# A change to a kernel

A Trainium2 kernel in raw Bass. Each change is traced through the code before it is run; then its result is given, and at the end why.

## The inputs

From the reference program:

~~~python
D_MODEL = 1024
BATCH = 1
SEQ = 256
DEPTH = 2
BRANCH_W = 512
N_BRANCH = 3
GM_GROUPS = 4
GM_GROUP_W = BRANCH_W // GM_GROUPS
GM_CHUNK = 128
RET_HEADS = 4
RET_HD = BRANCH_W // RET_HEADS
RET_CHUNK = 128
ROPE_BASE = 10000.0
GDN_HEADS = 4
GDN_HD = BRANCH_W // GDN_HEADS
GDN_CHUNK = 64
CONV_K = 3
EPS = 1e-6
IN_SPLITS = (BRANCH_W,) * 3 + (BRANCH_W,) * 4 + (BRANCH_W,) * 4 + (GDN_HEADS,) * 4
IN_COLS = sum(IN_SPLITS)
IN_OFFSETS = tuple(int(o) for o in np.cumsum(IN_SPLITS)[:-1])
F32 = jnp.float32
N_HYB = (DEPTH + 1) // 2
N_REC = DEPTH // 2
NORM_EPS = 1e-6
CONV_K_2 = 4
D_FF = 2816
D_SSM = D_MODEL
SSM_HEAD_DIM = 64
SSM_HEADS = D_SSM // SSM_HEAD_DIM
SSM_GROUPS = 2
SSM_STATE = 128
SSM_CONV_DIM = D_SSM + 2 * SSM_GROUPS * SSM_STATE
SSD_CHUNK = 128
FOX_HEAD_DIM = 128
FOX_HEADS = 8
D_FOX = FOX_HEADS * FOX_HEAD_DIM
Q_BLOCK = 128
HYB_IN = D_SSM + SSM_CONV_DIM + SSM_HEADS + 3 * D_FOX + FOX_HEADS
D_RNN = D_MODEL
RNN_BLOCKS = 8
RG_LRU_C = 8.0
def setup_inputs(seed=0):
    out = dict(first_inputs(seed))
    for name, value in second_inputs(seed + 1).items():
        if name != "x":
            out[name + "_2"] = value
    return out
def setup_inputs(seed=0):
    import zlib
    import numpy as np
    out = dict(_drawn_inputs(seed))
    spreads = {}
    factors = {'gm_ln_b': 6.426, 'rec_b_a_2': 30.761, 'rec_b_x_2': 8.0}
    for name, (base, spread) in spreads.items():
        noise = np.random.default_rng([zlib.crc32(name.encode()), seed]).standard_normal(out[name].shape)
        drawn = base * np.exp(spread * noise) if base else spread * noise
        out[name] = __import__('jax').numpy.asarray(drawn.astype(out[name].dtype))
    for name, factor in factors.items():
        out[name] = (out[name] * factor).astype(out[name].dtype)
    return out
~~~

## The kernel

This version passes the check below. Parts that the changes do not touch are left out, as marked.

~~~python
from contextlib import ExitStack
import concourse.bass as bass
from concourse import mybir
import numpy as np
F32 = mybir.dt.float32
F32R = mybir.dt.float32r
I32 = mybir.dt.int32
ALU = mybir.AluOpType
ACT = mybir.ActivationFunctionType
AX = mybir.AxisListType
P = 128
S = 256
M = S // P
D = 1024
DEPTH = 2
BW = 512
NH = 4
HD = 128
# ... lines 19 to 26 stand in the diff
               ("gu", 0), ("gv", 1), ("gz", 2))
FF_WIDTHS = (512,) * 5 + (256,)
# ... lines 29 to 33 left out
def pack_block(matrix, col, width, short_first=False):
    out, row = [], 0
    for kc in units_of(matrix.shape[0], width, short_first):
        u = np.zeros((P, UNIT), np.float32)
        part = matrix[row:row + kc * P, col:col + width].reshape(kc, P, width).transpose(1, 0, 2)
        u[:, :kc * width] = part.reshape(P, kc * width)
        out.append(u)
        row += kc * P
    return out
# ... lines 43 to 50 left out
def pack_weights(a):
    out = []
    for l in range(DEPTH):
        for _, b in W_IN_STAGES:
            out += pack_block(a["w_in"][l], 512 * b, 512)
        for part, n in (("w_gate", 0), ("w_gate", 1), ("w_branch_out", 0), ("w_branch_out", 1), ("w_gate", 2),
                        ("w_branch_out", 2)):
# ... lines 58 to 63 left out
    for _, col, n in HYB_SPLIT:
        for b in range(n):
            out += pack_block(a["hyb_w_in_2"][0], col + 512 * b, 512)
    for part in (a["hyb_w_out_2"][0][D:], a["hyb_w_out_2"][0][:D]):
        for b in range(2):
            out += pack_block(part, 512 * b, 512)
    out += pack_ffn(a["ffn_w_in_2"][0, 1], a["ffn_w_out_2"][0, 1])
# ... lines 71 to 78 stand in the diff
    return np.asarray(v, np.float32).reshape(-1, P).T
def rows(v):
# ... lines 81 to 109 left out
        parts = {
            "small_w": chunked(a["w_in"][l][:, 11 * 512:]), "norm_g": cols(a["norm_g"][l]),
            "conv": np.concatenate([cols(a["gdn_conv_w"][l, k]) for k in range(3)], 1),
            "dtb": rows(a["gdn_dt_bias"][l]), "a_log": rows(a["gdn_a_log"][l]),
            "ret_g": cols(a["ret_norm_g"][l]), "gdn_g": cols(a["gdn_norm_g"][l]),
            "b_s": np.asarray(a["gm_b_s"][l]).T, "decay": rows(a["ret_decay_logit"][l]),
# ... lines 116 to 120 left out
    parts = {
        "small_w": chunked(np.concatenate([w[:, 2560:2576], w[:, 5648:5656]], 1)),
        "g0": cols(g[0, 0]), "g2": cols(g[0, 2]), "g4": cols(g[0, 4]),
        "conv": np.concatenate([cols(a["ssm_conv_w_2"][0, k]) for k in range(4)], 1),
        "conv_b": cols(a["ssm_conv_b_2"][0]), "dtb": rows(a["ssm_dt_bias_2"][0]),
        "a_log": rows(a["ssm_a_log_2"][0]), "d": rows(a["ssm_d_2"][0]), "norm_g": cols(a["ssm_norm_g_2"][0]),
# ... lines 127 to 130 left out
    parts = {
        "g0": cols(g[1, 0]), "g2": cols(g[1, 2]), "g4": cols(g[1, 4]),
        "conv": np.concatenate([cols(a["rec_conv_w_2"][0, k]) for k in range(4)], 1),
        "conv_b": cols(a["rec_conv_b_2"][0]), "b_a": cols(a["rec_b_a_2"][0]), "b_x": cols(a["rec_b_x_2"][0]),
        "lam": cols(a["rec_lambda_2"][0]),
    }
# ... lines 137 to 148 left out
CONST_NAMES = ("ident", "up64", "lo64", "same64", "half0", "half1", "up128", "ones", "neg_causal")
# ... lines 150 to 180 left out
    def wait(self, name, k=1):
        self.seen[name] = self.seen.get(name, 0) + k
        self.eng.wait_ge(self.sems[name], self.seen[name])
    def sig(self, ins, name):
        ins.then_inc(self.sems[name], 1)
        self.wait(name)
    def step(self, ins):
        self.sig(ins, self.own)
class Stream:
    def __init__(self):
        self.split = self.used = self.block = 0
        self.evacs = {"evac_act": 0, "evac_dve": 0}
        self.history = []
def program(nc, x_in, weights, params, wide, token_mix, gate_mix, const, dist, out):
    NU = weights.shape[0]
    with ExitStack() as ctx:
# ... lines 197 to 203 stand in the diff
            "gram_done", "gt_done", "h_ready", "ident_landed", "inv_scaled", "inv_t", "inv_tm", "inv_x",
            "inv_y", "inv_yt", "kv_done", "lam_ready", "lin_done", "logits_read", "logits_ready", "low_ready",
            "low_t", "low_t_read", "mask_arg", "mask_ready", "mix_done", "mix_landed", "o_ready", "o_sq",
            "ot_ready", "out_landed", "out_read", "ov_done", "params_landed", "params_used", "probs_ready",
            "probs_t", "probs_t_read", "product_sq", "qk_done", "qk_ready", "qs_done", "r_ready", "rec_out",
            "rope_done", "row_done", "rs_ready", "rv_ready", "sc_masked", "sc_ready", "small_done",
            "small_read", "small_w_high", "small_w_low", "split_high", "split_low", "sq_done", "sq_free",
            "sq_ready", "ssd_decay", "ssd_done", "ssd_mask", "state_ready", "state_scaled", "sv_done",
            "sd_ready", "sb_ready", "rs_sd", "rs_var", "tile_done", "tr_done", "tr_high", "tr_low", "u_ready", "u_sqrt", "unit_used", "uw_done", "v_ready", "vd_ready",
# ... lines 213 to 222 stand in the diff
        hTl = sb("hTl", [P, KF, S], F32R)
        x = sb("x", [P, M, D])
        xn = sb("xn", [P, M * D])
        cst = sb("cst", [P, const.shape[1]])
# ... lines 227 to 231 left out
        pg = ctx.enter_context(nc.psum_tensor("pg", [P, 4, 512], F32))
        ps = ctx.enter_context(nc.psum_tensor("ps", [P, 4, 512], F32))
        C = {n: cst[:, i * P:(i + 1) * P] for i, n in enumerate(CONST_NAMES)}
        at = len(CONST_NAMES) * P
# ... lines 236 to 239 left out
        ident = C["ident"]
        def V(off, n=1024):
            return arena[:, off:off + n]
# ... lines 243 to 248 left out
        def rp(name):
            return par[:, RP[name][0]:RP[name][1]]
        def over(ap, n):
            return ap.unsqueeze(2).broadcast_to([ap.shape[0], ap.shape[1], n])
        def blocks(ap):
            return ap.rearrange("p (j m f) -> p j m f", m=M, f=CHUNK)
        def half(i):
            return slice(i * CHUNK, (i + 1) * CHUNK)
# ... lines 257 to 261 left out
        SS, RS, SS4, SX4 = sm[:, 0:2], sm[:, 2:4], sm[:, 4:8], sm[:, 940:944]
        SB, SBH, SD, VH = sm[:, 948:950], sm[:, 950:952], sm[:, 952:954], sm[:, 954:956]
        RECIP, TERM, JUNK = sm[:, 956:958], sm[:, 958:960], sm[:, 960:961]
# ... lines 265 to 276 left out
        EGL = sm[:, 176:208]
        EGS = sm[:, 208:224]
# ... lines 279 to 281 left out
        LAM, E8, TMP8 = sm[:, 336:344], sm[:, 8:16], sm[:, 16:24]
# ... lines 283 to 287 left out
        SAB, SG, SCUM = sm[:, 40:88], sm[:, 88:136], sm[:, 136:184]
# ... lines 289 to 291 left out
        NMAX, RSUM = sm[:, 600:616], sm[:, 616:632]
# ... lines 293 to 301 left out
        def spare(t, at, n=4):
# ... lines 303 to 314 left out
        HYB_BLOCKS = [b for v in (FOX_Q, FOX_K, FOX_V, HYB_Z) for b in column_halves(v, ACT.Copy)]
        HYB_BANK = 1
        def fox_probs(h):
# ... lines 318 to 323 stand in the diff
        DIST, MASKS, LN_GAINS, TOKEN_MIX = spare(plainh, 8), V(12288, 2048), V(8192), V(9216, 512)
        X_AT = KF - KD
        MERGED_AT = 12
        EARLY = range(X_AT // 2)
# ... lines 328 to 333 left out
        block = ctx.enter_context(nc.Block())
        @block.tensor
        def _(pe):
# ... lines 337 to 349 left out
                        pe.wait_ge(sem["split_low"], st.used + 1)
# ... lines 351 to 356 left out
                        last.then_inc(sem["unit_used"], 1)
# ... lines 358 to 368 left out
                    pe.wait_ge(sem["tr_low"], need)
                    groups["waited"] = need
            def products(pair, slot, w, i, ch, m, start, stop):
                low_parts_of(ch, m)
                return split_product(pg[:, 2 * pair + m, 0:w], hTh[:, ch, tile(m)], hTl[:, ch, tile(m)],
                                     wh[:, slot, i * w:(i + 1) * w], wl[:, slot, i * w:(i + 1) * w], start, stop)
# ... lines 375 to 380 left out
                            pe.wait_ge(sem["split_low"], first + u + 1)
# ... lines 382 to 388 left out
                                last.then_inc(sem["unit_used"], 1)
# ... lines 390 to 410 left out
                        pe.wait_ge(sem["split_low"], st.used + 1)
# ... lines 412 to 415 left out
                                last.then_inc(sem["unit_used"], 1)
# ... lines 417 to 423 left out
                        tile_after_tile(pair, w, units[-2:], not plain, True, tail, 1, "tile_done", early)
# ... lines 425 to 443 left out
            def first_tile(dst):
                def between(n):
                    if n in (5, 6):
                        c.wait("x_ready")
                        tile_groups(0, dst, n - 5)
                return between
# ... lines 450 to 453 left out
                        pe.wait_ge(sem["tr_low"], n - 3)
# ... lines 455 to 465 left out
                        pe.wait_ge(sem["tr_low"], n - 3)
# ... lines 467 to 479 left out
                    pe.wait_ge(sem["tr_low"], groups["made"])
# ... lines 481 to 497 left out
                    pe.wait_ge(sem["evac_act"], st.evacs["evac_act"] - 2 + t)
# ... lines 499 to 506 left out
                    last.then_inc(sem["conv_tr"], 1)
# ... lines 508 to 521 left out
                    last.then_inc(sem["back_tr"], 1)
# ... lines 523 to 534 left out
                pe.wait_ge(sem["const_landed"], 16)
# ... lines 536 to 658 left out
                pe.wait_ge(sem["tr_low"], groups["made"])
# ... lines 660 to 685 left out
                pe.wait_ge(sem["mix_landed"], 16 * (l + 1))
# ... lines 687 to 719 left out
                        pe.wait_ge(sem["evac_dve"], st.evacs["evac_dve"] - 1)
                        transpose_groups(hid, [g for g in EARLY if g // 2 == j - 1], 0)
                def late():
                    pe.wait_ge(sem["evac_dve"], hidden_done)
# ... lines 724 to 732 left out
                pe.wait_ge(sem["evac_act"], st.evacs["evac_act"])
# ... lines 734 to 742 left out
                    last.then_inc(sem["conv_tr"], 1)
# ... lines 744 to 752 left out
                last.then_inc(sem["back_tr"], 1)
# ... lines 754 to 805 left out
                pe.wait_ge(sem["evac_act"], st.evacs["evac_act"])
# ... lines 807 to 840 left out
                                first_tile(X_AT), 1, "tile_done")
# ... lines 842 to 848 left out
                    pe.wait_ge(sem["split_low"], st.used + 1)
# ... lines 850 to 854 left out
                    last.then_inc(sem["unit_used"], 1)
# ... lines 856 to 879 left out
            def fox_values(h, v):
# ... lines 881 to 885 left out
                pe.matmul(ps[:, 3, P:2 * P], pT[:, P:2 * P], v[:, 0, h, :], start=True, stop=False)
# ... lines 887 to 927 stand in the diff
                    features_of_x()
# ... lines 929 to 938 left out
        def _(act):
            c = Counter(act, sem, "act_step")
            st = Stream()
            def pump(to):
# ... lines 943 to 952 stand in the diff
                    st.used += len(units_of(rows_, w))
                    pump(st.used + 2)
                    if by == "evac_act":
                        act.wait_ge(sem["unit_used"], st.used)
                        read(i, 2 * (st.block % 2), w).then_inc(sem["evac_act"], 1)
                    st.evacs[by] += 1
                    st.block += 1
                pump(st.used + 3)
            prepared, plan = [0], []
            def plan_blocks(blocks):
                prepared[0] = 0
                plan[:] = blocks
            def prepare(n):
                before = prepared[0] // 4
                prepared[0] += n
                st.used += prepared[0] // 4 - before
                pump(st.used + 2)
                if prepared[0] // KD > before // 2:
                    first, second, f = plan[before // 2]
                    act.wait_ge(sem["unit_used"], st.used - (prepared[0] // 4) % 2)
                    pair = 2 * (st.block % 2)
                    c.step(act.activation(first, pg[:, pair, :], f, scale=RS[:, 0:1]))
                    act.activation(second, pg[:, pair + 1, :], f, scale=RS[:, 1:2])\
                       .then_inc(sem["evac_act"], 1)
                    st.evacs["evac_act"] += 1
                    st.block += 1
# ... lines 979 to 992 left out
                    last.then_inc(sem["tr_high"], 1)
# ... lines 994 to 1004 left out
                        last.then_inc(sem["x_squares"], 1)
# ... lines 1006 to 1016 left out
                def read(i, pair, w):
                    d3 = rawp[i].rearrange("p (m d) -> p m d", m=M)
                    return read_pair(d3, pair, ACT.Copy)
# ... lines 1020 to 1028 left out
                    act.activation(cvp[t], cvp[t], ACT.Silu).then_inc(sem["conv_act"], 1)
# ... lines 1030 to 1045 left out
                last.then_inc(sem["back_read"], 1)
# ... lines 1047 to 1117 left out
                    def read(i, pair, w):
                        g = V(2048 + 2048 * (n % 2), 2048).rearrange("p (m d) -> p m d", m=M)
                        o = 512 * (first + i)
                        return read_pair(g[:, :, o:o + 512], pair, ACT.Sigmoid)
# ... lines 1122 to 1130 left out
                act.wait_ge(sem["evac_dve"], first_used)
# ... lines 1132 to 1146 left out
                c.wait("tile_done")
# ... lines 1148 to 1166 left out
                act.wait_ge(sem["unit_used"], st.used)
# ... lines 1168 to 1171 left out
            def gemm_out(rows_, between=None):
                for i in range(2):
                    for n in range(len(units_of(rows_, 512))):
                        st.used += 1
                        if between and i == 0 and n == 1:
                            pump(st.used + 2)
                            between()
                    if i == 0:
                        pump(st.used + 2)
                        product_squares(i, 2 * (st.block % 2))
                    st.evacs["evac_dve"] += 1
                    st.block += 1
                pump(st.used + 1)
            def tile_split(m, gain, dst, b):
                for g in (2 * b, 2 * b + 1):
# ... lines 1187 to 1189 left out
                    for j in range(2):
                        k = 2 * g + j
                        last = act.activation(hTh[:, dst + k, tile(m)], ps[:, bank, j * P:(j + 1) * P], ACT.Copy,
                                              scale=gain(k))
                    last.then_inc(sem["tr_high"], 1)
            def tile_squares(i, by_half=False):
                for j in range(2):
                    m, b = (j, i) if by_half else (i, j)
                    c.wait("x_ready")
                    last = act.activation(xn[:, 0:512], x[:, m, 512 * b:512 * b + 512], ACT.Square,
                                          accum_out=SX4[:, 2 * b + m:2 * b + m + 1])
                    if (m, b) != (1, 1):
                        c.step(last)
                    else:
                        last.then_inc(sem["x_squares"], 1)
            def norm_root(m, sums):
                pair = 2 * ((st.block - 1) % 2)
                if sums:
                    c.wait("x_sum")
                src = x[:, m, 512:D] if sums else pg[:, pair + m, :]
# ... lines 1210 to 1224 stand in the diff
                    pump(st.used + 3)
                    tile_squares(0)
                    for b in range(2):
                        tile_split(1, gain, dst, b)
                    tile_squares(1)
                    c.wait("rs_var")
                    act.activation(RSD, RS, ACT.Sqrt).then_inc(sem["rs_sd"], 1)
                    c.wait("rs_ready")
            def gains(name):
                return lambda k: name[:, k:k + 1]
# ... lines 1235 to 1244 left out
            def hybrid():
# ... lines 1246 to 1256 left out
                act.activation(V(3072, 3072), V(3072, 3072), ACT.Silu).then_inc(sem["conv_act"], 1)
# ... lines 1258 to 1263 left out
                last.then_inc(sem["back_read"], 1)
# ... lines 1265 to 1284 left out
                for h in range(9):
# ... lines 1286 to 1290 left out
                    if h < 8:
# ... lines 1292 to 1295 left out
                        act.activation(pr[:, P:3 * P], pr[:, P:3 * P], ACT.Exp, bias=NMAX[:, 2 * h + 1:2 * h + 2],
                                       accum_out=RSUM[:, 2 * h + 1:2 * h + 2]).then_inc(sem["probs_ready"], 1)
# ... lines 1298 to 1302 left out
                act.wait_ge(sem["evac_act"], st.evacs["evac_act"])
                act.activation(HYB_Z, HYB_Z, ACT.Silu).then_inc(sem["z_ready"], 1)
                pump(st.used + 4)
                c.wait("o_sq")
                for m in range(M):
                    for g in range(2):
                        last = act.activation(V(6144, 512),
                                              xs[:, 512 * (2 * m + g):512 * (2 * m + g) + 512], ACT.Square,
                                              accum_out=SS4[:, 2 * m + g:2 * m + g + 1])
# ... lines 1312 to 1317 left out
                gemm_out(D)
            def recurrent():
# ... lines 1320 to 1356 stand in the diff
                    features_of_x(gains(fp("norm_g")))
                else:
                    act.wait_ge(sem["params_landed"], 16 * l)
                    next_layer_x(gains(fp("norm_g")))
# ... lines 1361 to 1370 left out
            next_x(gains(spar("g4")), X_AT)
            ffn()
            act.wait_ge(sem["params_landed"], 16 * 3)
            next_x(gains(rp("g0")), X_AT)
# ... lines 1375 to 1381 stand in the diff
        def _(dve):
            c = Counter(dve, sem, "dve_step")
            st = Stream()
            tt, ts, stt = dve.tensor_tensor, dve.tensor_scalar, dve.scalar_tensor_tensor
            def pump(to):
                while st.split < min(to, NU):
# ... lines 1388 to 1394 stand in the diff
                for i, (w, by) in enumerate(zip(widths, evacs)):
                    st.used += len(units_of(rows_, w))
                    pump(st.used + 2)
                    if by == "evac_dve":
                        if read is not None:
                            dve.wait_ge(sem["unit_used"], st.used)
                            last = read(i, 2 * (st.block % 2), w)
                            if last is not None:
                                c.sig(last, "evac_dve")
                    st.evacs[by] += 1
                    st.block += 1
                pump(st.used + 3)
            prepared = [0]
            def prepare(n):
                before = prepared[0]
                prepared[0] += n
                st.used += prepared[0] // 4 - before // 4
                pump(st.used + 2)
                if prepared[0] // KD > before // KD:
                    st.evacs["evac_act"] += 1
                    st.block += 1
            made = [0]
# ... lines 1417 to 1430 left out
                    last.then_inc(sem["tr_low"], 1)
# ... lines 1432 to 1528 left out
                dve.wait_ge(sem["const_landed"], 16)
# ... lines 1530 to 1601 left out
                    dve.tensor_copy(VN, ps[:, 0, :]).then_inc(sem["vn_ready"], 1)
# ... lines 1603 to 1645 left out
                dve.wait_ge(sem["evac_act"], ret_qk_read[0])
# ... lines 1647 to 1653 left out
                tt(o_acc, o_acc, DELTA_Z, ALU.mult).then_inc(sem["y_ready"], 1)
# ... lines 1655 to 1694 left out
                last.then_inc(sem["y_ready"], 1)
            def gmlp_values(l):
                dve.wait_ge(sem["evac_act"], st.evacs["evac_act"])
                dve.wait_ge(sem["wide_landed"], 16 * (l + 1))
# ... lines 1699 to 1722 left out
                last.then_inc(sem["y_ready"], 1)
            def merge_out(l):
                def read_branch(n):
                    def read(i, pair, w):
                        if i == 0:
                            dve.wait_ge(sem["evac_act"], st.evacs["evac_act"])
                        g = V(2048 + 2048 * (n % 2), 2048).rearrange("p (m d) -> p m d", m=M)
                        o = slice(512 * i, 512 * i + 512)
                        dst = V(0 if n == 0 else 6144, 2048).rearrange("p (m d) -> p m d", m=M)
                        last = tt(dst[:, :, o], g[:, :, o], pg[:, pair:pair + 2, :], ALU.mult)
                        if n == 2:
                            c.sig(last, "evac_dve")
                            y = V(0, 2048).rearrange("p (m d) -> p m d", m=M)
                            tt(y[:, :, o], y[:, :, o], dst[:, :, o], ALU.add).then_inc(sem["y_ready"], 1)
                            return None
                        return last
# ... lines 1739 to 1763 left out
                dve.wait_ge(sem["unit_used"], st.used)
# ... lines 1765 to 1771 left out
                c.wait("tile_done")
# ... lines 1773 to 1775 left out
                dve.wait_ge(sem["unit_used"], st.used)
# ... lines 1777 to 1788 left out
                dve.wait_ge(sem["unit_used"], st.used)
# ... lines 1790 to 1811 left out
                        dve.wait_ge(sem["wide_landed"], 16 * (DEPTH + 1 + posts[0]))
# ... lines 1813 to 1834 left out
            def tile_update(m, half, sums):
                if sums:
# ... lines 1837 to 1840 left out
                    c.wait("product_sq")
                    stt(VH[:, m:m + 1], SS4[:, 2 + m:3 + m], -0.5 * half / D, SBH[:, m:m + 1], ALU.mult, ALU.add)
                else:
                    pair = 2 * ((st.block - 1) % 2)
                    c.wait("product_sq")
# ... lines 1846 to 1853 left out
                for b in range(2):
                    o = slice(512 * b, 512 * b + 512)
                    if sums:
# ... lines 1857 to 1872 stand in the diff
                    for b in range(2):
                        tile_split(1, gain, dst, b)
                    pump(st.used + 3)
                    c.wait("x_squares")
# ... lines 1877 to 1884 left out
            def gains(name):
                return lambda k: name[:, k:k + 1]
            def ffn():
                hid = V(0, 2 * FF).rearrange("p (m f) -> p m f", m=M)
                at_ = 0
                def read(i, pair, w):
                    dve.wait_ge(sem["evac_act"], st.evacs["evac_act"])
                    for m in range(M):
                        last = stt(hid[:, m, at_:at_ + w], pg[:, pair + m, 0:w], RS[:, m:m + 1], hid[:, m, at_:at_ + w],
                                   ALU.mult, ALU.mult)
                    return last
# ... lines 1896 to 1901 left out
            def hybrid():
# ... lines 1903 to 2004 left out
                last.then_inc(sem["y_ready"], 1)
# ... lines 2006 to 2009 left out
            def fox_read(h):
# ... lines 2011 to 2014 left out
                for m in range(M):
# ... lines 2016 to 2074 stand in the diff
                c.wait("x_ready")
            for l in range(DEPTH):
# ... lines 2077 to 2095 left out
            dve.wait_ge(sem["params_landed"], 16 * 3)
            next_x(0.5, gains(rp("g0")), X_AT)
# ... lines 2098 to 2104 stand in the diff
        def _(sp):
# ... lines 2106 to 2119 stand in the diff
                pool.dma_start(DIST, dist).then_inc(sem["dist_landed"], 16)
                c.wait("o_ready", 4)
                pool.dma_start(LN_GAINS, wide[7 + l]).then_inc(sem["wide_landed"], 16)
                pool.dma_start(TOKEN_MIX, token_mix[l]).then_inc(sem["mix_landed"], 16)
                if l == DEPTH - 1:
                    pool.wait_ge(sem["mix_done"], DEPTH)
# ... lines 2126 to 2128 left out
            c.wait("x_ready", 2 + 4 * (DEPTH - 1))
            for i in range(6):
                c.wait("x_ready", 4)
                pool.dma_start(V(13824), wide[i]).then_inc(sem["wide_landed"], 16)
                if i == 2:
                    pool.dma_start(V(11776, 2048).rearrange("p (t n) -> p t n", t=2),
                                   gate_mix.rearrange("t p n -> p t n")).then_inc(sem["mix_landed"], 16)
# ... lines 2136 to 2145 left out
def kernel(**inputs):
# ... lines 2147 to 2155 left out
    for name, v in arrays.items():
        args.append(nc.dram_tensor(name, v.shape, mybir.dt.from_np(v.dtype), kind="ExternalInput").ap())
    args.append(nc.dram_tensor("y_out", (1, S, D), F32, kind="ExternalOutput").ap())
    program(nc, *args)
    return run(nc, [arrays], core_ids=[0]).results[0]["y_out"]
~~~

## The check

Each version is built for the chip and then run in the instruction-level simulator with its race detector on. The run must end, and the outputs must be finite and agree with the reference within bounds. A version can fail by a data race, a semaphore race, a deadlock, NaN or inf, wrong values, a read of memory that it has not written, or a refusal by the build. The simulator fills memory that was never written with NaN and refuses most reads of bytes that still belong to an earlier tile.

## Change 1, to the kernel above

~~~diff
--- before.py
+++ after.py
@@ -19,8 +19,7 @@
 FF = 2816
 EPS = 1e-6
 UNIT = 2048
-RAW_SLOTS = 3
-SPLIT_SLOTS = 3
+SPLIT_SLOTS = 4
 KD = D // P
 KF = FF // P
 W_IN_STAGES = (("dq", 7), ("dk", 8), ("dv", 9), ("dz", 10), ("rq", 3), ("rk", 4), ("rv", 5), ("rz", 6),
@@ -71,8 +70,9 @@
     out += pack_ffn(a["ffn_w_in_2"][1, 0], a["ffn_w_out_2"][1, 0])
     for b in (2, 3, 0, 1):
         out += pack_block(a["rec_w_in_2"][0], 512 * b, 512)
-    for b in range(2):
-        out += pack_block(a["rec_w_out_2"][0], 512 * b, 512)
+    for part in (a["rec_w_out_2"][0][:BW], a["rec_w_out_2"][0][BW:]):
+        for b in range(2):
+            out += pack_block(part, 512 * b, 512)
     out += pack_ffn(a["ffn_w_in_2"][1, 1], a["ffn_w_out_2"][1, 1])
     return np.stack(out)
 def cols(v):
@@ -197,7 +197,7 @@
         def sb(name, shape, dt=F32):
             return ctx.enter_context(nc.sbuf_tensor(name, shape, dt))
         SEMS = (
-            "a_ready", "act_step", "back_read", "back_tr", "cb_ready", "const_landed", "conv_act", "conv_read",
+            "a_ready", "act_step", "back_read", "back_tr", "cb_ready", "const_landed", "conv_act", "conv_first", "conv_read",
             "conv_tr", "cum_done", "cum_exp", "cum_read", "cum_t", "cum_t_read", "decay_ready", "delta_z_ready",
             "dist_landed", "dist_ready", "dve_step", "evac_act", "evac_dve", "feat_read", "feat_tr",
             "final_g_landed", "first_params_landed", "fox_done", "fox_read", "gate_abs", "gate_exp", "gate_g",
@@ -213,10 +213,11 @@
             "vn_ready", "wide_landed", "ws_done", "z_ready", "x_landed", "x_sum", "x_ready", "x_squares", "y_ready",
         )
         sem = {n: ctx.enter_context(nc.semaphore(n)) for n in SEMS}
-        weight_landed = [ctx.enter_context(nc.semaphore(f"weight_landed{i}")) for i in range(RAW_SLOTS)]
-        raw = sb("raw", [P, RAW_SLOTS, UNIT])
+        weight_landed = [ctx.enter_context(nc.semaphore(f"weight_landed{i}")) for i in range(SPLIT_SLOTS)]
+        with nc.sbuf_tensor("raw", [P, SPLIT_SLOTS, UNIT], F32) as raw:
+            pass
+        wl = sb("wl", [P, SPLIT_SLOTS, UNIT], F32R)
         wh = sb("wh", [P, SPLIT_SLOTS, UNIT], F32R)
-        wl = sb("wl", [P, SPLIT_SLOTS, UNIT], F32R)
         with nc.sbuf_tensor("plainh", [P, KF, S], F32) as plainh, nc.sbuf_tensor("plainl", [P, KF, S], F32) as plainl:
             pass
         hTh = sb("hTh", [P, KF, S], F32R)
@@ -318,6 +319,7 @@
             return V(12288 + 384 * (h % 2), 384)
         def fox_probs_t(h):
             return V(13056 + 384 * (h % 2), 384)
+        REC_OUT_AT = 8
         REC_BLOCKS = column_halves(REC_GATE, ACT.Gelu_apprx_tanh)
         IN_SCAN = 3 + 4 * 2 + 3
         PREPARE_AFTER_SCAN = 8 * KD - (3 + 5 + 3 + 3 + 2 + 1 + 1 + 4 + 4 + 2 * 5) - IN_SCAN - 4 - 4
@@ -887,41 +889,80 @@
                 last = pe.matmul(ps[:, 3, P:2 * P], pT[:, 2 * P:3 * P], v[:, 1, h, :], start=False, stop=True)
                 last.then_inc(sem["fox_done"], 1)
             def recurrent():
-                gemm(D, (512,) * 2, ("evac_act",) * 2, head=True)
-                pe.wait_ge(sem["evac_act"], st.evacs["evac_act"])
                 xr = V(0, 2048).rearrange("p (m f) -> p m f", m=M)
-                for g in range(4):
-                    for j in range(2):
-                        for m in range(M):
-                            last = pe.transpose(ps[:, g, (2 * j + m) * P:(2 * j + m + 1) * P],
-                                                xr[:, m, (2 * g + j) * P:(2 * g + j + 1) * P], ident)
-                    last.then_inc(sem["conv_tr"], 1)
-                prepare(6)
-                prepare(6)
-                c.wait("conv_read", 4)
-                pe.wait_ge(sem["mix_landed"], 16 * (DEPTH + 1))
                 xT = V(4096, 2048).rearrange("p (n s) -> p n s", n=8)
-                for t in range(2):
+                gt = V(2048, 2048).rearrange("p (m f) -> p m f", m=M)
+                def turned(src, i, done):
+                    for g in (2 * i, 2 * i + 1):
+                        for j in range(2):
+                            for m in range(M):
+                                last = pe.transpose(ps[:, g, (2 * j + m) * P:(2 * j + m + 1) * P],
+                                                    src[:, m, (2 * g + j) * P:(2 * g + j + 1) * P], ident)
+                        if done == "conv_tr" or g % 2:
+                            last.then_inc(sem[done], 1)
+                def linear(i, t):
                     wt = V(11776 + 1024 * t).rearrange("p (n k) -> p n k", n=8)
-                    for n in range(8):
+                    for n in range(4 * i, 4 * i + 4):
                         last = pe.matmul(ps[:, n // 2, (n % 2) * S:(n % 2 + 1) * S], wt[:, n, :], xT[:, n, :],
                                          start=True, stop=True)
                     last.then_inc(sem["lin_done"], 1)
-                    prepare(2)
-                    c.wait("r_ready")
+                def first_turned():
+                    pe.wait_ge(sem["evac_act"], st.evacs["evac_act"])
+                    turned(xr, 0, "conv_tr")
+                gemm(D, (512,), ("evac_act",), head=True)
+                gemm(D, (512,), ("evac_act",), inside=(0, 1, first_turned))
+                pe.wait_ge(sem["mix_landed"], 16 * (DEPTH + 1))
+                c.wait("conv_read", 2)
+                linear(0, 0)
+                prepare(2)
                 pe.wait_ge(sem["evac_act"], st.evacs["evac_act"])
-                gt = V(2048, 2048).rearrange("p (m f) -> p m f", m=M)
-                for g in range(4):
-                    for j in range(2):
-                        for m in range(M):
-                            last = pe.transpose(ps[:, g, (2 * j + m) * P:(2 * j + m + 1) * P],
-                                                gt[:, m, (2 * g + j) * P:(2 * g + j + 1) * P], ident)
-                last.then_inc(sem["gt_done"], 1)
+                turned(xr, 1, "conv_tr")
+                c.wait("r_ready")
+                linear(0, 1)
+                prepare(6)
+                c.wait("conv_read", 2)
+                linear(1, 0)
+                prepare(2)
+                c.wait("r_ready", 2)
+                linear(1, 1)
+                pe.wait_ge(sem["evac_act"], st.evacs["evac_act"])
+                turned(gt, 0, "gt_done")
+                prepare(6)
+                c.wait("r_ready")
+                pe.wait_ge(sem["evac_act"], st.evacs["evac_act"])
+                turned(gt, 1, "gt_done")
                 for k in range(KD):
                     for m in range(M):
-                        group_of[(k, m)] = groups["made"] + 1 + k // 4
+                        group_of[(REC_OUT_AT + k, m)] = groups["made"] + 1 + k // 4
                 groups["made"] += 2
-                gemm(D, (512,) * 2, ("evac_dve",) * 2, tail=first_tile(X_AT))
+                half_rows_out()
+            def half_rows_out():
+                pairs = [(st.block + b) % 2 for b in range(2)]
+                for b in range(2):
+                    pe.wait_ge(sem[st.history[b - 2][0]], st.history[b - 2][1])
+                    pe.wait_ge(sem["split_low"], st.used + 1)
+                    for i in range(4):
+                        for m in range(M):
+                            last = products(pairs[b], st.used % SPLIT_SLOTS, 512, i, REC_OUT_AT + i, m, i == 0, False)
+                    last.then_inc(sem["unit_used"], 1)
+                    st.used += 1
+                after = first_tile(X_AT)
+                for m in range(M):
+                    for b in range(2):
+                        if m == 0:
+                            pe.wait_ge(sem["split_low"], st.used + b + 1)
+                        for i in range(4):
+                            last = products(pairs[b], (st.used + b) % SPLIT_SLOTS, 512, i, REC_OUT_AT + 4 + i, m, False,
+                                            i == 3)
+                            if i == 3:
+                                last.then_inc(sem["unit_used" if m else "tile_done"], 1)
+                            if m:
+                                after(4 * b + i + 1)
+                st.used += 2
+                for b in range(2):
+                    st.evacs["evac_dve"] += 1
+                    st.history.append(("evac_dve", st.evacs["evac_dve"]))
+                    st.block += 1
             pe.wait_ge(sem["ident_landed"], 16)
             for l in range(DEPTH):
                 if l == 0:
@@ -943,10 +984,8 @@
                 while st.split < min(to, NU):
                     u = st.split
                     slot = u % SPLIT_SLOTS
-                    act.wait_ge(weight_landed[u % RAW_SLOTS], 16 * (u // RAW_SLOTS + 1))
-                    if u >= SPLIT_SLOTS:
-                        act.wait_ge(sem["unit_used"], u - SPLIT_SLOTS + 1)
-                    act.activation(wh[:, slot, :], raw[:, u % RAW_SLOTS, :], ACT.Copy).then_inc(sem["split_high"], 1)
+                    act.wait_ge(weight_landed[slot], 16 * (u // SPLIT_SLOTS + 1))
+                    act.activation(wh[:, slot, :], raw[:, slot, :], ACT.Copy).then_inc(sem["split_high"], 1)
                     st.split += 1
             def gemm(rows_, widths, evacs, read=None):
                 for i, (w, by) in enumerate(zip(widths, evacs)):
@@ -1210,15 +1249,27 @@
                 c.sig(act.activation(V(2048, 512), src, ACT.Square, accum_out=SS4[:, 2 + m:3 + m]), "product_sq")
                 act.activation(SD[:, m:m + 1], SS4[:, 2 + m:3 + m], ACT.Sqrt, bias=SB[:, m:m + 1], scale=1.0 / D)\
                    .then_inc(sem["sd_ready"], 1)
-            def next_x(gain, dst=0, sums=False):
+            def first_block_squares(m):
+                pair = 2 * (st.block % 2)
+                c.sig(act.activation(V(2048, 512), pg[:, pair + m, :], ACT.Square, accum_out=SS4[:, m:m + 1]),
+                      "product_sq")
                 c.wait("sb_ready")
-                c.step(act.activation(JUNK, SB[:, 0:1], ACT.Sqrt))
+            def next_x(gain, dst=0, sums=False, both_late=False):
+                if not both_late:
+                    c.wait("sb_ready")
+                    c.step(act.activation(JUNK, SB[:, 0:1], ACT.Sqrt))
                 c.wait("tile_done")
+                if both_late:
+                    first_block_squares(0)
+                    c.wait("tile_done")
                 norm_root(0, sums)
                 if gain is not None:
                     tile_split(0, gain, dst, 0)
                     pump(st.used + 2)
                     tile_split(0, gain, dst, 1)
+                if both_late:
+                    act.wait_ge(sem["unit_used"], st.used - 1)
+                    first_block_squares(1)
                 act.wait_ge(sem["unit_used"], st.used)
                 norm_root(1, sums)
                 if gain is not None:
@@ -1320,37 +1371,65 @@
                 def read(i, pair, w):
                     return read_pair(V(0, 2048).rearrange("p (m f) -> p m f", m=M)[:, :, 512 * i:512 * i + 512], pair,
                                      ACT.Copy)
-                gemm(D, (512,) * 2, ("evac_act",) * 2, read)
-                plan_blocks(REC_BLOCKS)
+                def half(off, i):
+                    return V(off + 1024 * i).rearrange("p (n s) -> p n s", n=4)
+                def first_tap(g):
+                    c.wait("conv_tr")
+                    for k in (2 * g, 2 * g + 1):
+                        last = act.activation(V(4096 + S * k, S), ps[:, g, (k % 2) * S:(k % 2 + 1) * S], ACT.Identity,
+                                              scale=rp("conv")[:, 24 + k:25 + k], bias=rp("conv_b")[:, k:k + 1])
+                    last.then_inc(sem["conv_first"], 1)
+                def gates(i, t):
+                    c.wait("lin_done")
+                    for j in range(4):
+                        n = 4 * i + j
+                        last = act.activation(half(6144 + 2048 * t, i)[:, j, :],
+                                              ps[:, n // 2, (n % 2) * S:(n % 2 + 1) * S], ACT.Sigmoid,
+                                              bias=rp("b_a" if t == 0 else "b_x")[:, n:n + 1])
+                    last.then_inc(sem["r_ready"], 1)
+                def decays(i):
+                    c.wait("a_ready")
+                    la = V(6144 + 1024 * i)
+                    act.activation(V(10240 + 1024 * i), la, ACT.Tanh)
+                    c.step(act.activation(V(4096 + 1024 * i), la, ACT.Exp, scale=2.0))
+                    act.activation(la, la, ACT.Exp).then_inc(sem["u_ready"], 1)
+                def root(i):
+                    c.wait("u_sqrt")
+                    a2 = V(10240 + 1024 * i)
+                    act.activation(a2, a2, ACT.Sqrt, scale=-1.0).then_inc(sem["h_ready"], 1)
+                def high(i):
+                    c.wait("rec_out")
+                    at = REC_OUT_AT + 4 * i
+                    act.activation(hTh[:, at:at + 4, :], half(8192, i), ACT.Copy).then_inc(sem["tr_high"], 1)
+                gemm(D, (512,), ("evac_act",), read)
                 c.step(act.activation(E8, rp("lam"), ACT.Abs))
                 c.step(act.activation(E8, E8, ACT.Exp, scale=-1.0))
                 act.activation(LAM, E8, ACT.Ln, bias=1.0).then_inc(sem["lam_ready"], 1)
+                for g in (0, 1):
+                    first_tap(g)
+                gemm(D, (512,), ("evac_act",), lambda i, pair, w: read(1, pair, w))
+                plan_blocks(REC_BLOCKS)
+                gates(0, 0)
+                prepare(2)
+                for g in (2, 3):
+                    first_tap(g)
+                gates(0, 1)
+                decays(0)
                 prepare(6)
+                gates(1, 0)
+                prepare(2)
+                gates(1, 1)
+                root(0)
+                decays(1)
+                high(0)
                 prepare(6)
-                for t in range(2):
-                    c.wait("lin_done")
-                    dst = V(6144 + 2048 * t, 2048).rearrange("p (n s) -> p n s", n=8)
-                    for n in range(8):
-                        last = act.activation(dst[:, n, :], ps[:, n // 2, (n % 2) * S:(n % 2 + 1) * S], ACT.Sigmoid,
-                                              bias=rp("b_a" if t == 0 else "b_x")[:, n:n + 1])
-                    last.then_inc(sem["r_ready"], 1)
-                    if t == 0:
-                        prepare(2)
-                c.wait("a_ready")
-                c.step(act.activation(V(10240, 2048), V(6144, 2048), ACT.Tanh))
-                for i in range(2):
-                    act.activation(V(6144 + 1024 * i), V(6144 + 1024 * i), ACT.Exp).then_inc(sem["u_ready"], 1)
-                prepare(2)
-                for i in range(2):
-                    c.wait("u_sqrt")
-                    a2 = V(10240 + 1024 * i)
-                    act.activation(a2, a2, ACT.Sqrt, scale=-1.0).then_inc(sem["h_ready"], 1)
-                for i in range(2):
-                    c.wait("rec_out")
-                    act.activation(hTh[:, 4 * i:4 * i + 4, :], V(8192 + 1024 * i).rearrange("p (n s) -> p n s", n=4),
-                                   ACT.Copy).then_inc(sem["tr_high"], 1)
+                root(1)
+                high(1)
                 made[0] += 2
-                gemm_out(D)
+                st.used += 4
+                st.evacs["evac_dve"] += 2
+                st.block += 2
+                pump(st.used + 1)
             for l in range(DEPTH):
                 if l == 0:
                     act.wait_ge(sem["first_params_landed"], 16)
@@ -1375,7 +1454,7 @@
             ffn()
             next_x(gains(rp("g2")))
             recurrent()
-            next_x(gains(rp("g4")), X_AT)
+            next_x(gains(rp("g4")), X_AT, both_late=True)
             ffn()
             next_x(None)
         @block.vector
@@ -1388,7 +1467,7 @@
                     u = st.split
                     slot = u % SPLIT_SLOTS
                     dve.wait_ge(sem["split_high"], u + 1)
-                    tt(wl[:, slot, :], raw[:, u % RAW_SLOTS, :], wh[:, slot, :], ALU.subtract)\
+                    tt(wl[:, slot, :], raw[:, slot, :], wh[:, slot, :], ALU.subtract)\
                         .then_inc(sem["split_low"], 1)
                     st.split += 1
             def gemm(rows_, widths, evacs, read=None):
@@ -1857,16 +1936,28 @@
                         c.sig(ts(x[:, m, o], XN[:, m, o], SS[:, m:m + 1], None, ALU.mult), "x_ready")
                     else:
                         c.sig(stt(x[:, m, o], XN[:, m, o], SS[:, m:m + 1], x[:, m, o], ALU.mult, ALU.add), "x_ready")
-            def next_x(half, gain=None, dst=0, sums=False):
+            def first_block_update(m, half):
+                pair = 2 * (st.block % 2)
+                c.wait("product_sq")
+                ts(SBH[:, m:m + 1], SS4[:, m:m + 1], -0.5 * half / D, -0.5 * half * EPS, ALU.mult, ALU.add)
+                c.sig(ts(SB[:, m:m + 1], SS4[:, m:m + 1], 1.0 / D, EPS, ALU.mult, ALU.add), "sb_ready")
+                c.sig(tt(XN[:, m, 0:512], pg[:, pair + m, :], G[:, 0:512], ALU.mult), "evac_dve" if m else "dve_step")
+            def next_x(half, gain=None, dst=0, sums=False, both_late=False):
                 c.wait("tile_done")
+                if both_late:
+                    first_block_update(0, half)
+                    c.wait("tile_done")
                 tile_update(0, half, sums)
                 if gain is not None:
                     tile_split(0, gain, dst, 0)
                     pump(st.used + 2)
                     tile_split(0, gain, dst, 1)
+                if both_late:
+                    dve.wait_ge(sem["unit_used"], st.used - 1)
+                    first_block_update(1, half)
                 dve.wait_ge(sem["unit_used"], st.used)
                 tile_update(1, half, sums)
-                if sums:
+                if sums or both_late:
                     st.evacs["evac_dve"] += 2
                     st.block += 2
                 if gain is not None:
@@ -2016,59 +2107,70 @@
                     last = ts(o[:, m, h, :], ps[:, 3, m * P:(m + 1) * P], RSUM[:, 2 * h + m:2 * h + m + 1], None, ALU.mult)
                 c.sig(last, "fox_read")
             def recurrent():
-                gemm(D, (512,) * 2, ("evac_act",) * 2)
-                w, b = rp("conv"), rp("conv_b")
+                w = rp("conv")
                 xT = V(4096, 2048).rearrange("p (n s) -> p n s", n=8)
-                for g in range(4):
-                    c.wait("conv_tr")
+                def later_taps(g):
+                    c.wait("conv_first")
                     ks = (2 * g, 2 * g + 1)
-                    src = {k: ps[:, g, (k % 2) * S:(k % 2 + 1) * S] for k in ks}
-                    for k in ks:
-                        last = ts(xT[:, k, :], src[k], w[:, 24 + k:25 + k], b[:, k:k + 1], ALU.mult, ALU.add)
-                    c.step(last)
                     for tap in (2, 1, 0):
                         sh = 3 - tap
                         for k in ks:
-                            last = stt(xT[:, k, sh:S], src[k][:, 0:S - sh], w[:, 8 * tap + k:8 * tap + k + 1],
-                                       xT[:, k, sh:S], ALU.mult, ALU.add)
+                            last = stt(xT[:, k, sh:S], ps[:, g, (k % 2) * S:(k % 2 + 1) * S - sh],
+                                       w[:, 8 * tap + k:8 * tap + k + 1], xT[:, k, sh:S], ALU.mult, ALU.add)
                         if tap:
                             c.step(last)
                     c.sig(last, "conv_read")
-                prepare(6)
-                prepare(6)
+                def half(off, i):
+                    return V(off + 1024 * i).rearrange("p (n s) -> p n s", n=4)
+                def decay_input(i):
+                    c.wait("r_ready")
+                    tt(half(6144, i), half(6144, i), over(LAM[:, 4 * i:4 * i + 4], S), ALU.mult)
+                    c.wait("r_ready")
+                    tt(half(8192, i), half(8192, i), half(4096, i), ALU.mult).then_inc(sem["a_ready"], 1)
+                    c.wait("a_ready")
+                def root_input(i):
+                    c.wait("u_ready")
+                    th = V(10240 + 1024 * i)
+                    c.sig(stt(th, V(4096 + 1024 * i), 1.0, th, ALU.add, ALU.mult), "u_sqrt")
+                def scan(i):
+                    c.wait("h_ready")
+                    u, h, a = half(8192, i), half(4096, i), half(6144, i)
+                    c.step(tt(u, u, half(10240, i), ALU.mult))
+                    for n in range(4):
+                        last = dve.tensor_tensor_scan(h[:, n, :], a[:, n, :], u[:, n, :], 0.0, ALU.mult, ALU.add)
+                    c.step(last)
+                    c.wait("gt_done")
+                    c.sig(tt(u, h, ps[:, 2 * i:2 * i + 2, :].rearrange("p b (k s) -> p (b k) s", k=2), ALU.mult),
+                          "rec_out")
+                def low(i):
+                    c.wait("tr_high")
+                    ch = slice(REC_OUT_AT + 4 * i, REC_OUT_AT + 4 * i + 4)
+                    tt(hTl[:, ch, :], half(8192, i), hTh[:, ch, :], ALU.subtract).then_inc(sem["tr_low"], 1)
+                gemm(D, (512,), ("evac_act",))
                 log_sigmoid(rp("lam"))
                 c.step(ts(LAM, LAM, 8.0, None, ALU.mult))
-                c.wait("r_ready")
-                la = V(6144, 2048).rearrange("p (n s) -> p n s", n=8)
-                c.sig(tt(la, la, over(LAM, S), ALU.mult), "a_ready")
+                for g in (0, 1):
+                    later_taps(g)
+                gemm(D, (512,), ("evac_act",))
                 prepare(2)
-                c.wait("r_ready")
-                u = V(8192, 2048)
-                c.step(tt(u, u, V(4096, 2048), ALU.mult))
-                parts = [[V(o + 1024 * i) for o in (6144, 4096, 10240, 8192)] for i in range(2)]
-                for a, a2, th, _ in parts:
-                    c.wait("u_ready")
-                    c.step(tt(a2, a, a, ALU.mult))
-                    c.sig(stt(th, a2, 1.0, th, ALU.add, ALU.mult), "u_sqrt")
+                for g in (2, 3):
+                    later_taps(g)
+                decay_input(0)
+                prepare(6)
+                root_input(0)
                 prepare(2)
-                for i, (a, h, th, u) in enumerate(parts):
-                    c.wait("h_ready")
-                    c.step(tt(u, u, th, ALU.mult))
-                    h3, u3, a3 = (v.rearrange("p (n s) -> p n s", n=4) for v in (h, u, a))
-                    for n in range(4):
-                        last = dve.tensor_tensor_scan(h3[:, n, :], a3[:, n, :], u3[:, n, :], 0.0, ALU.mult, ALU.add)
-                    c.step(last)
-                    if i == 0:
-                        c.wait("gt_done")
-                    c.sig(tt(u3, h3, ps[:, 2 * i:2 * i + 2, :].rearrange("p b (k s) -> p (b k) s", k=2), ALU.mult),
-                          "rec_out")
-                for i, (_, _, _, u) in enumerate(parts):
-                    c.wait("tr_high")
-                    ch = slice(4 * i, 4 * i + 4)
-                    tt(hTl[:, ch, :], u.rearrange("p (n s) -> p n s", n=4), hTh[:, ch, :],
-                       ALU.subtract).then_inc(sem["tr_low"], 1)
+                decay_input(1)
+                scan(0)
+                root_input(1)
+                low(0)
+                prepare(6)
+                scan(1)
+                low(1)
                 made[0] += 2
-                gemm_out(D, 1.0)
+                st.used += 4
+                pump(st.used + 1)
+                dve.wait_ge(sem["wide_landed"], 16 * (DEPTH + 1 + posts[0]))
+                posts[0] += 1
             dve.wait_ge(sem["x_landed"], 16)
             for b in range(2):
                 dve.engine_nop().then_inc(sem["x_ready"], 1)
@@ -2098,7 +2200,7 @@
             ffn()
             next_x(0.5, gains(rp("g2")))
             recurrent()
-            next_x(1.0, gains(rp("g4")), X_AT)
+            next_x(1.0, gains(rp("g4")), X_AT, both_late=True)
             ffn()
             next_x(0.5)
         @block.sync
@@ -2106,14 +2208,14 @@
             sp.dma_start(x[:, :, :], x_in.rearrange("a (m p) d -> p (a m) d", p=P)).then_inc(sem["x_landed"], 16)
             sp.dma_start(par[:, :], params[0]).then_inc(sem["first_params_landed"], 16)
             for u in range(NU):
-                if u >= RAW_SLOTS:
-                    sp.wait_ge(sem["split_low"], u - RAW_SLOTS + 1)
-                sp.dma_start(raw[:, u % RAW_SLOTS, :], weights[u]).then_inc(weight_landed[u % RAW_SLOTS], 16)
+                if u >= SPLIT_SLOTS:
+                    sp.wait_ge(sem["unit_used"], u - SPLIT_SLOTS + 1)
+                sp.dma_start(raw[:, u % SPLIT_SLOTS, :], weights[u]).then_inc(weight_landed[u % SPLIT_SLOTS], 16)
         @block.gpsimd
         def _(pool):
             c = Counter(pool, sem, None)
             pool.dma_start(ident, const[:, 0:P]).then_inc(sem["ident_landed"], 16)
-            pool.wait_ge(weight_landed[RAW_SLOTS - 1], 16)
+            pool.wait_ge(weight_landed[SPLIT_SLOTS - 1], 16)
             pool.dma_start(cst[:, P:], const[:, P:]).then_inc(sem["const_landed"], 16)
             for l in range(DEPTH):
                 pool.wait_ge(sem["x_ready"], 2 + 4 * l)
~~~

### Trace

1. Hunks, in order.
- `RAW_SLOTS` goes and `SPLIT_SLOTS` becomes 4.
- `rec_w_out_2` is packed as two row halves, two column blocks each.
- `conv_first` is a new semaphore. `weight_landed` has 4 entries. `raw` is allocated and released, then `wl` is allocated, then `wh`.
- `REC_OUT_AT = 8`.
- PE `recurrent` is split into halves over `ps` banks 0-1 and 2-3; `half_rows_out` is new.
- ACT `pump` loses its `unit_used` wait. `next_x` gains `both_late`. ACT `recurrent` takes the first tap and works by halves.
- DVE gets the same treatment: in-place low split, `first_block_update`, halves.
- SP's raw DMA waits for `unit_used`; pool waits on `weight_landed[3]`.

2. Space. Old total is three times 3 * 8192 = 73728 bytes per partition. New is `wl` and `wh` at 32768 each, 65536. It shrinks, and releasing `raw` just before `wl` follows the `plainh`/`hTh` pattern.

3. Does the alias of `raw` and `wl` race? For unit 4 (slot 0), SP waits `unit_used` >= 1. PE gives that after unit 0's matmuls, which waited `split_low` >= 1, which DVE gave after reading raw slot 0, after `split_high` 1 from ACT. So every old reader of `raw`, `wl` and `wh` in slot 0 is finished before the DMA. ACT's dropped `unit_used` wait is carried by `weight_landed[slot]` >= 32. DVE's `tt(wl, raw, wh, subtract)` writes exactly the elements it reads, in 1x fp32 form. The Trainium skill says `tensor_tensor` has no two-port split, so in-place is sound.

4. Does the tighter DMA starve a pump? `pump(used + 3)` needs unit used+2, hence `unit_used` >= used-1. The old ACT wait for that unit was >= used. Even `pump(st.used + 4)` now needs used, formerly used+1. No new cycle. Pool's `weight_landed[3]` >= 16 is met by unit 3, which has no wait; unit 7 adds to it only after four units are used.

5. Weight order: units U..U+3 are (rows 0-511, b0), (same, b1), (rows 512-1023, b0), (same, b1). `half_rows_out` reads chunks 8-11 with U, U+1 and 12-15 with U+2, U+3. These match.

6. PE `ps` banks. `first_turned` writes banks 0-1 after block 0 consumed all `hT` groups. ACT and DVE read them; `linear(0,0)` overwrites after `conv_read` 2. `linear(0,1)` waits one `r_ready`. `turned(xr,1)` fills banks 2-3, `linear(1,0)` waits the next two `conv_read`. `c.wait("r_ready", 2)` brings the count to 3: gates(0,0), (0,1), (1,0) are done, so `linear(1,1)` may write 2-3 and `turned(gt,0)` banks 0-1. The fourth `r_ready` guards `turned(gt,1)`. All overwrites are guarded.

7. Is there a cycle among PE, ACT and DVE? ACT `gates(0,0)` follows its block 1 evacuation, which `turned(xr,1)` needs. `first_tap(2)` comes after `prepare(2)`, and `turned(xr,1)` needs no later ACT work. DVE `decay_input(0)` needs two `r_ready`; ACT `decays(0)` follows. `root(0)` needs `root_input(0)`, issued before DVE's second `prepare(2)`. `scan(0)` needs `gt_done` 1, which needs the first gate block's evacuation, in ACT's first `prepare(6)`, and the third `r_ready`, from `gates(1,0)`. `decays(1)` follows `root(0)` and `decay_input(1)`; then `high(0)` follows `scan(0)`. The last `prepare(6)` precedes `root(1)` on ACT and supplies `gt_done` 2. Prepare counts are 2+6+2+6 = 16 on all three, two blocks of 8. It drains.

8. Arena overlaps. `decays(0)` overwrites V(4096) with exp(2la): PE's last read of xT channels 0-3 is `linear(0,1)`, and `gates(0,1)` waited its `lin_done`; DVE's read is before `a_ready`. `decays(1)` writes 11264-12287, over the t=0 weights for n = 0..3 at 11776-12287, last read by `linear(0,0)`. The formula is sound: (exp(2la)+1)*tanh(la), negated by `scale=-1.0`, is 1-a².

9. `X_AT` is 22-8 = 14, so output chunks 14 and 15 collide with the next x. `tile_split(0)` writes tile(0) only, after the second `tile_done`, when every m=0 product is done; m=1 products read tile(1). `tile_split(1)` follows `unit_used` >= U+4. `group_of[(14,1)]` is not touched by tile 0's groups. No overlap in time.

10. `next_x` with `both_late`. ACT added 2 to `st.block`, so `2 * (st.block % 2)` is the first output pair; DVE has not added yet, same parity. `norm_root` and `tile_update` use block-1, the second pair, on both. `first_block_squares(1)` waits `unit_used` >= U+3, which is b0's m=1 stop. ACT and DVE reads of one `pg` bank are ordered by `product_sq`. `first_block_update(1)` gives `evac_dve`, and the evacs and block advance by 2 afterwards. `SB`, `SBH` and `SS4` columns are written before use. The gain's `wide_landed` wait was kept at the end of DVE `recurrent`.

11. `after(4 * b + i + 1)` runs 1..8 and hits 5 and 6 at b=1, after `unit_used` U+3. Its `x_ready` comes from `tile_update(0)`, which needs only two `tile_done`. Closed.

12. Moved waiters on counted semaphores. `Counter.wait` counts per engine. `conv_tr` was waited by DVE in `recurrent`; now ACT waits `c.wait("conv_tr")`. Earlier layers also increment it ("conv_tr" on PE lines near 506 and 742). If ACT never waited for those, its count would be low and the wait would pass early, letting ACT read `ps` before the transposes: a race. Which engine waits there is in left-out lines, so it stays open. Other moved waits keep their engine: `lin_done`, `u_sqrt` and `rec_out` on ACT; `u_ready`, `h_ready` and `gt_done` on DVE; `conv_first` is new.

13. PE `gemm(..., inside=...)` and its handling lie in left-out lines; its intended moment, during block 1, is consistent with ACT's `first_tap` before its block 1 pump, since block 0 ended with `pump(st.used + 3)`.

14. Weighing: no printed line shows a fault. The riskiest new access is the DMA into `raw` over `wl`, closed by `sp.wait_ge(sem["unit_used"], u - SPLIT_SLOTS + 1)`. The residual risk is ACT's `conv_tr` count, which would show as a data race. The forecast is a pass, with that reservation.

Verdict before the run: it passes the check (chance of passing: 64 in 100).

### Result

The version failed with a data race.

~~~text
PsumBankConflict: PSUM bank conflict (core 0): Activation READ(ps) and the earlier PE WRITE(ps) both use PSUM bank 4, partitions 0-31, and nothing orders them: the earlier instruction is PE instruction #7707 and engine Activation is only synchronized with PE instructions through #7691.
Prior Instruction I-8475 :  PE Matmult out=[dt.float32@ps_set+384:[[2048, 128], [1, 128]]] in=[dt.float32@cst_set:[[2176, 128], [1, 128]], dt.float32@arena_set+1152:[[14848, 128], [1, 128]]] start_tensor_calc=True stop_tensor_calc=True is_transpose=True tile_size=(128, 128) tile_position=(0, 0)  update:S[conv_tr]++1
Current Instruction I-11365 : ACT Activation wait:S[conv_tr]>=1 out=[dt.float32@arena_set+4096:[[14848, 128], [1, 256]]] in=[dt.float32@ps_set:[[2048, 128], [1, 256]], dt.float32@par_set+56:[[340, 128], [1, 1]], dt.float32@par_set+48:[[340, 128], [1, 1]], 0] func=ActivationFunctionType.Identity 
~~~

## Why change 1 failed

Another version passed the same check. Against the failing version:

~~~diff
--- before.py
+++ after.py
@@ -210,7 +210,7 @@
             "small_read", "small_w_high", "small_w_low", "split_high", "split_low", "sq_done", "sq_free",
             "sq_ready", "ssd_decay", "ssd_done", "ssd_mask", "state_ready", "state_scaled", "sv_done",
             "sd_ready", "sb_ready", "rs_sd", "rs_var", "tile_done", "tr_done", "tr_high", "tr_low", "u_ready", "u_sqrt", "unit_used", "uw_done", "v_ready", "vd_ready",
-            "vn_ready", "wide_landed", "ws_done", "z_ready", "x_landed", "x_sum", "x_ready", "x_squares", "y_ready",
+            "vn_ready", "wide_landed", "ws_done", "z_ready", "x_landed", "x_sum", "x_ready", "x_squares", "xr_turned", "y_ready",
         )
         sem = {n: ctx.enter_context(nc.semaphore(n)) for n in SEMS}
         weight_landed = [ctx.enter_context(nc.semaphore(f"weight_landed{i}")) for i in range(SPLIT_SLOTS)]
@@ -898,7 +898,7 @@
                             for m in range(M):
                                 last = pe.transpose(ps[:, g, (2 * j + m) * P:(2 * j + m + 1) * P],
                                                     src[:, m, (2 * g + j) * P:(2 * g + j + 1) * P], ident)
-                        if done == "conv_tr" or g % 2:
+                        if done == "xr_turned" or g % 2:
                             last.then_inc(sem[done], 1)
                 def linear(i, t):
                     wt = V(11776 + 1024 * t).rearrange("p (n k) -> p n k", n=8)
@@ -908,7 +908,7 @@
                     last.then_inc(sem["lin_done"], 1)
                 def first_turned():
                     pe.wait_ge(sem["evac_act"], st.evacs["evac_act"])
-                    turned(xr, 0, "conv_tr")
+                    turned(xr, 0, "xr_turned")
                 gemm(D, (512,), ("evac_act",), head=True)
                 gemm(D, (512,), ("evac_act",), inside=(0, 1, first_turned))
                 pe.wait_ge(sem["mix_landed"], 16 * (DEPTH + 1))
@@ -916,7 +916,7 @@
                 linear(0, 0)
                 prepare(2)
                 pe.wait_ge(sem["evac_act"], st.evacs["evac_act"])
-                turned(xr, 1, "conv_tr")
+                turned(xr, 1, "xr_turned")
                 c.wait("r_ready")
                 linear(0, 1)
                 prepare(6)
@@ -1374,7 +1374,7 @@
                 def half(off, i):
                     return V(off + 1024 * i).rearrange("p (n s) -> p n s", n=4)
                 def first_tap(g):
-                    c.wait("conv_tr")
+                    c.wait("xr_turned")
                     for k in (2 * g, 2 * g + 1):
                         last = act.activation(V(4096 + S * k, S), ps[:, g, (k % 2) * S:(k % 2 + 1) * S], ACT.Identity,
                                               scale=rp("conv")[:, 24 + k:25 + k], bias=rp("conv_b")[:, k:k + 1])
~~~

The message names the pair. I-8475 is the last transpose of group 0 in `turned(xr, 0, "conv_tr")`: its output at `ps`+384 and input at arena+1152 fit g=0, j=1, m=1. I-11365 is ACT's `first_tap(0)`, reading `ps` bank 0, which the checker calls PSUM bank 4.

`first_tap` guards itself with `c.wait("conv_tr")`. `Counter.wait` starts each name at `self.seen.get(name, 0)` per engine, so ACT's first wait on this semaphore is `wait:S[conv_tr]>=1`, as the message prints. PE had already raised `conv_tr` in earlier blocks (`last.then_inc(sem["conv_tr"], 1)`), so the value is met before `recurrent` begins. ACT is synchronized only through PE instruction #7691, before #7707.

In the passing kernel the same transposes were waited for by DVE's `c.wait("conv_tr")`; DVE's own cumulative count, likely advanced by every earlier round, protected them.

The repair gives these transposes their own semaphore `xr_turned`: four increments, four ACT waits, starting at zero. That is a cure. `"xr_turned" or g % 2` keeps one increment per group.

The rule comes from the code's counter and the message. The result on a chip would likely be wrong too (not run): ACT may read before the transposes land, and the Trainium skill's page "PSUM — Partial Sum Buffer" says that two engines at one bank and quadrant at once raise `PSUM_COLLISION` and that colliding reads mostly return wrong data.

The trace in hindsight. Step 12 reached the place: "If ACT never waited for those, its count would be low and the wait would pass early". It then left the matter open, and step 14 named the DMA into `raw` as the riskiest access and rated a pass. The printed code leaned the other way. The removed DVE lines hold `c.wait("conv_tr")` in `recurrent`, and `Counter` counts per engine and per name, so DVE was most likely the engine whose count had followed the increments of earlier blocks. Moving the wait to ACT needed an equal past on ACT, and no printed ACT line supplies one, while two earlier PE sites print increments of `conv_tr`.

Step 6 was false as a result. "All overwrites are guarded" rests on ACT's first tap following the transposes. With ACT's wait stale, `conv_first` and then `conv_read` can be raised too early, so the writes of the transposes need not be ordered with ACT's reads or with DVE's. `linear(0, 0)` still follows those reads through `conv_read`, but it may take a wrong `xT`. The recounts in steps 4, 8 and 10 stand.

To carry over. When a wait on a cumulative semaphore moves to another engine whose wait counts are kept separately, check that the new engine has counted every earlier increment; otherwise its first wait is already met.
